# A change to a kernel

A Trainium2 kernel in raw Bass for eight cores. Each change is traced through the code before it is run; then its result is given, and at the end why.

## The inputs

From the reference program:

~~~python
D_MODEL = 1024
BATCH = 8
SEQ = 4096
DEPTH = 2
PLE_DIM = 256
N_MIXERS = 2
N_GLA_LAYERS = (DEPTH + 1) // 2
N_SWA_LAYERS = DEPTH // 2
GLA_HEADS = 4
GLA_DK = D_MODEL // 2 // GLA_HEADS
GLA_DV = D_MODEL // GLA_HEADS
GLA_LOWRANK = 16
GLA_TAU = 16.0
GLA_CHUNK = 64
GLA_IN_COLS = 2 * GLA_HEADS * GLA_DK + 2 * GLA_HEADS * GLA_DV + GLA_LOWRANK
SWA_HEAD_DIM = 64
SWA_Q_HEADS = D_MODEL // SWA_HEAD_DIM
SWA_KV_HEADS = 4
SWA_WINDOW = 128
SWA_BLOCK = 128
SWA_IN_COLS = (SWA_Q_HEADS + 2 * SWA_KV_HEADS) * SWA_HEAD_DIM
D_FF = 4 * D_MODEL
DEEPNORM_ALPHA = (2.0 * DEPTH) ** 0.25
DEEPNORM_BETA = (8.0 * DEPTH) ** -0.25
LN_EPS = 1e-5
RMS_EPS = 1e-5
kernel_name = 'hybrid_gla_swa_sink_deepnorm'
def setup_inputs(seed: int = 0) -> dict:
    key = jax.random.key(seed)
    ks = jax.random.split(key, 22)
    nrm = jax.random.normal
    f32 = jnp.float32
    D = D_MODEL
    x = nrm(ks[0], (BATCH, SEQ, D), f32)
    p = nrm(ks[1], (DEPTH, BATCH, SEQ, PLE_DIM), f32)
    gla_w_in = nrm(ks[2], (N_GLA_LAYERS, D, GLA_IN_COLS), f32) * D ** -0.5
    gla_w_gk_up = nrm(ks[3], (N_GLA_LAYERS, GLA_LOWRANK, GLA_HEADS * GLA_DK), f32) * GLA_LOWRANK ** -0.5
    gla_b_gk = 0.1 * nrm(ks[4], (N_GLA_LAYERS, GLA_HEADS * GLA_DK), f32)
    gla_norm_g = 1.0 + 0.02 * nrm(ks[5], (N_GLA_LAYERS, GLA_DV), f32)
    gla_w_out = nrm(ks[6], (N_GLA_LAYERS, GLA_HEADS * GLA_DV, D), f32) * (GLA_HEADS * GLA_DV) ** -0.5 * DEEPNORM_BETA
    swa_w_qkv = nrm(ks[7], (N_SWA_LAYERS, D, SWA_IN_COLS), f32) * D ** -0.5
    swa_b_qkv = 0.02 * nrm(ks[8], (N_SWA_LAYERS, SWA_IN_COLS), f32)
    swa_sinks = 0.5 * nrm(ks[9], (N_SWA_LAYERS, SWA_Q_HEADS), f32)
    swa_w_out = nrm(ks[10], (N_SWA_LAYERS, SWA_Q_HEADS * SWA_HEAD_DIM, D), f32) * (SWA_Q_HEADS * SWA_HEAD_DIM) ** -0.5 * DEEPNORM_BETA
    swa_b_out = 0.02 * nrm(ks[11], (N_SWA_LAYERS, D), f32)
    mlp_w_up = nrm(ks[12], (DEPTH, D, D_FF), f32) * D ** -0.5
    mlp_w_down = nrm(ks[13], (DEPTH, D_FF, D), f32) * D_FF ** -0.5 * DEEPNORM_BETA
    ln1_g = 1.0 + 0.02 * nrm(ks[14], (DEPTH, D), f32)
    ln1_b = 0.02 * nrm(ks[15], (DEPTH, D), f32)
    ln2_g = 1.0 + 0.02 * nrm(ks[16], (DEPTH, D), f32)
    ln2_b = 0.02 * nrm(ks[17], (DEPTH, D), f32)
    ple_w_proj = nrm(ks[18], (DEPTH, PLE_DIM, D), f32) * PLE_DIM ** -0.5
    ple_w_gate = nrm(ks[19], (DEPTH, D, D), f32) * D ** -0.5
    ple_b_gate = 0.02 * nrm(ks[20], (DEPTH, D), f32)
    return {'x': x, 'p': p,
            'gla_w_in': gla_w_in, 'gla_w_gk_up': gla_w_gk_up, 'gla_b_gk': gla_b_gk,
            'gla_norm_g': gla_norm_g, 'gla_w_out': gla_w_out,
            'swa_w_qkv': swa_w_qkv, 'swa_b_qkv': swa_b_qkv, 'swa_sinks': swa_sinks,
            'swa_w_out': swa_w_out, 'swa_b_out': swa_b_out,
            'mlp_w_up': mlp_w_up, 'mlp_w_down': mlp_w_down,
            'ln1_g': ln1_g, 'ln1_b': ln1_b, 'ln2_g': ln2_g, 'ln2_b': ln2_b,
            'ple_w_proj': ple_w_proj, 'ple_w_gate': ple_w_gate, 'ple_b_gate': ple_b_gate}
~~~

## The kernel

This version passes the check below. Parts that the changes do not touch are left out, as marked.

~~~python
from contextlib import ExitStack
import numpy as np
import concourse.bass as bass
import concourse.mybir as mybir
from concourse.bass_utils import run_bass_kernel_spmd
F32 = mybir.dt.float32
BF16 = mybir.dt.bfloat16
AF = mybir.ActivationFunctionType
ALU = mybir.AluOpType
ENGS = ["pe", "dve", "act", "pool", "sp"]
D = 1024
SEQ = 4096
NB = 8
G = 512
NT = G // 128
UW = 4096
ALPHA = float((2.0 * 2) ** 0.25)
LN_EPS = 1e-5
RMS_EPS = 1e-5
GLA_TAU = 16.0
# ... lines 21 to 26 stand in the diff
    count = [0]
    def __init__(self):
        self.i = None
# ... lines 30 to 38 stand in the diff
        self.writes = tuple(r.name if isinstance(r, Bank) else r for r in writes)
        self.dma_key = dma_key
# ... lines 41 to 46 stand in the diff
        self.ready = None
        self.rank = 0
        self.seq = 0
        self.token = None
        self.signal = False
        self.clock = None
        self.waits = None
        self.t0 = 0.0
        self.t1 = 0.0
class Until:
    def __init__(self, ready):
        self.ready = ready
# ... lines 59 to 65 stand in the diff
        self.ops = {e: [] for e in ENGS}
        self.last_w = {}
        self.readers = {}
        self.order = []
        self.free = {e: 0.0 for e in ENGS}
        self.dma_free = 0.0
        self.bank_free = {b: 0.0 for b in range(nbanks)}
        self.bank_users = {b: [] for b in range(nbanks)}
# ... lines 74 to 79 stand in the diff
                o.deps[id(w)] = w
            if r.startswith("ps"):
                for rd in self.readers.get(r, ()):
                    o.soft[id(rd)] = rd
        for r in o.writes:
            w = self.last_w.get(r)
            if w is not None:
                o.deps[id(w)] = w
            for rd in self.readers.get(r, ()):
                o.deps[id(rd)] = rd
        for r in o.reads:
            self.readers.setdefault(r, []).append(o)
        for r in o.writes:
            self.last_w[r] = o
# ... lines 94 to 96 left out
    def dep_time(self, o, eng):
        t = 0.0
        for ds in (o.deps, o.soft):
            for d in ds.values():
                e = d.t1 + (0.0 if d.eng == eng and d.dma_key is None else self.HOP)
# ... lines 102 to 104 left out
    def start_of(self, o):
        if o.ready is None:
            for ds in (o.deps, o.soft):
                for d in ds.values():
                    if not d.done:
                        return None
            for d in o.after:
                if not d.done:
                    return None
            o.ready = [(f, self.dep_time(o, f[0])) for f in o.forms]
        bank_t = 0.0
        if o.fill:
            if len(self.bank_free) < len(o.fill):
                return None
            bank_t = sorted(self.bank_free.values())[len(o.fill) - 1] + self.HOP
        best = None
        for f, t in o.ready:
            s = max(t, bank_t, self.free[f[0]])
            if best is None or s + f[2] < best[0]:
                best = (s + f[2], s, f)
        o.eng, o.fn, o.cost = best[2]
        return best[1]
    def commit(self, o, t0):
        for b in o.fill:
            i = min(self.bank_free, key=lambda k: (self.bank_free[k], k))
            del self.bank_free[i]
            b.i = i
            for u in self.bank_users[i]:
                o.deps[id(u)] = u
            self.bank_users[i] = []
        o.t0 = t0
        if o.dma_key is not None:
            self.free[o.eng] = t0 + 0.06
            self.dma_free = max(self.dma_free, t0) + o.cost / self.DMA_RATE
            o.t1 = self.dma_free + self.DMA_LAT
        else:
            self.free[o.eng] = t0 + o.cost
# ... lines 142 to 147 stand in the diff
                if u is not None:
                    us[id(u)] = u
            self.bank_users[b.i] = list(us.values())
        self.ops[o.eng].append(o)
        self.order.append(o)
    def op(self, eng, fn, reads=(), writes=(), cost=0.2, dma_key=None):
        o = Op([(eng, fn, cost)], reads, writes, dma_key)
        self.name(o)
        self.commit(o, self.start_of(o))
        return o
    def add(self, gen, rank, early=0.0):
        self.streams.append([rank, gen, None, [], early, False])
    def run(self):
        while True:
            moved = True
            while moved:
                moved = False
                for s in self.streams:
                    while not s[5] and len(s[3]) < self.WINDOW:
                        if s[2] is None:
# ... lines 168 to 173 left out
                        if isinstance(rq, Until):
                            if not rq.ready():
                                break
                        else:
                            self.name(rq)
                            s[3].append(rq)
# ... lines 180 to 182 left out
            for s in self.streams:
                behind = False
                for o in s[3]:
# ... lines 186 to 192 left out
                    key = (t, o.rank, s[0], o.seq)
# ... lines 194 to 202 left out
    def plan(self):
        for o in self.order:
            deps = dict(o.deps)
# ... lines 206 to 212 left out
        for o in self.order:
            if o.dma_key is not None:
                key = "d_" + str(o.dma_key)
                counts[key] = counts.get(key, 0) + 16
                o.token = (key, counts[key])
            elif o.signal:
                key = "e_" + o.eng
# ... lines 220 to 255 left out
    def emit_engine(self, eng, h, sems):
        for o in self.ops[eng]:
# ... lines 258 to 260 left out
            if o.token is not None:
                k, v = o.token
                ins.then_inc(sems[k], 16 if o.dma_key is not None else 1)
class Ring:
    def __init__(self, name, slots, units):
        self.name = name
        self.slots = slots
        self.units = units
        self.loaded = 0
        self.taken = 0
        self.used = set()
# ... lines 272 to 296 left out
L0_N = 26
L1_UNITS = dict(q=0, kv=2, wo=3, up=5, dn=13, gt=21)
L1_N = 23
UNITS = (L0_UNITS, L1_UNITS)
NU = L0_N + L1_N
# ... lines 302 to 304 left out
def prep_shared(inp):
# ... lines 306 to 321 left out
    wpj = np.stack([_tm(f(inp["ple_w_proj"][l]), 512) for l in range(2)])
# ... lines 323 to 336 left out
    for l in range(2):
        for nm in ("ln1_g", "ln1_b", "ln2_g", "ln2_b"):
            cols.append(f(inp[nm][l]).reshape(8, 128).T)
    small = np.ascontiguousarray(np.concatenate(cols, axis=1))
    assert small.shape[1] == SM_W, small.shape
    bgr = np.ascontiguousarray(f(inp["ple_b_gate"]))
    return dict(ws=ws, wpj=wpj, lnr=lnr, bor=bor, wgl=wgl, wgu=wgu, small=small, bgr=bgr)
def prep_core(x, p):
    T = x.shape[0]
    ng = T // G
    xt = np.ascontiguousarray(x.reshape(ng, G, 8, 128).transpose(0, 3, 2, 1)).reshape(ng, 128, 8 * G)
    pt = np.ascontiguousarray(p.reshape(2, ng, G, 2, 128).transpose(0, 1, 4, 3, 2)).reshape(2, ng, 128, 2 * G)
    return dict(x=np.ascontiguousarray(x), xt=xt, pt=pt)
def job_of(j):
    return (j // 4) * 2 + (j % 2), (j // 2) % 2
def build_nc(n_groups=8):
    T = n_groups * G
    NJ = 2 * n_groups
    nc = bass.Bass("TRN2", target_bir_lowering=False, dynamic_dma_scratch_size=8192)
    x_d = nc.dram_tensor("x", [T, D], F32, kind="ExternalInput").ap()
    xt_d = nc.dram_tensor("xt", [n_groups, 128, 8 * G], F32, kind="ExternalInput").ap()
    pt_d = nc.dram_tensor("pt", [2, n_groups, 128, 2 * G], F32, kind="ExternalInput").ap()
    ws_d = nc.dram_tensor("ws", [NU, 128, UW], F32, kind="ExternalInput").ap()
    wpj_d = nc.dram_tensor("wpj", [2, 128, 2048], F32, kind="ExternalInput").ap()
    lnr_d = nc.dram_tensor("lnr", [4, 128, 2 * D], F32, kind="ExternalInput").ap()
    bor_d = nc.dram_tensor("bor", [128, D], F32, kind="ExternalInput").ap()
    wgl_d = nc.dram_tensor("wgl", [128, 128], F32, kind="ExternalInput").ap()
    wgu_d = nc.dram_tensor("wgu", [16, 512], F32, kind="ExternalInput").ap()
    sm_d = nc.dram_tensor("small", [128, SM_W], F32, kind="ExternalInput").ap()
# ... lines 366 to 371 stand in the diff
    with st:
        def sb(name, shape, dt):
            return st.enter_context(nc.sbuf_tensor(name, shape, dt))
        h_tok = [sb(f"h{c}", [128, NT, D], F32) for c in range(2)]
        xT = [sb(f"xT{c}", [128, 8, G], BF16) for c in range(2)]
        hid = sb("hid", [128, 32, G], BF16)
        mring = [sb(f"mring{i}", [128, UW], BF16) for i in range(3)]
        sring = [sb(f"sring{i}", [128, UW], BF16) for i in range(3)]
        NAR = 33
        ar = sb("ar", [128, NAR * 512], BF16)
        fbuf = [sb(f"fbuf{i}", [128, G], F32) for i in range(4)]
        tmpa = [sb(f"tmpa{i}", [128, G], F32) for i in range(2)]
        lnr = sb("lnr_sb", [128, 2, D], F32)
        xnb = sb("xnb", [128, NT, D], BF16)
        S_f = sb("S_f", [128, 4, 256], F32)
        S_b = [sb(f"S_b{i}", [128, 4, 256], BF16) for i in range(2)]
        pT = sb("pT", [128, 2, G], BF16)
        wpj = sb("wpj_sb", [128, 2048], BF16)
# ... lines 390 to 397 left out
        rmask = sb("rmask", [128, G], BF16)
        nbgk = sb("nbgk", [128, 4], F32)
        esink = sb("esink", [128, 8], F32)
        mv = [sb(f"mv{c}", [128, NT, 2], F32) for c in range(2)]
        bst = [sb(f"bst{c}", [128, NT, 12], F32) for c in range(2)]
        lnv = [sb(f"lnv{c}", [128, NT], F32) for c in range(2)]
        rstd = [sb(f"rstd{c}", [128, NT], F32) for c in range(2)]
        nmr = [sb(f"nmr{c}", [128, NT], F32) for c in range(2)]
        ebl = sb("ebl", [128, 4, NT], F32)
# ... lines 407 to 413 left out
        def hn(c, t, hs=(0, 1)):
            return [f"h{c}_{t}_{hf}" for hf in hs]
        def xn(c, ts=range(NT), kcs=range(8)):
            return [f"xT{c}_{t}_{kc}" for t in ts for kc in kcs]
        qtT = [blk(hd) for hd in range(4)]
        ktT = [blk(4 + hd) for hd in range(4)]
        A_Q, A_K, A_V, A_G, A_KH, A_KHT, A_A, A_GKL, A_OG = 0, 4, 8, 16, 24, 26, 28, 30, 31
        v_tok = lambda t, hd: ar[:, (A_V + t * 2) * 512 + hd * 256:(A_V + t * 2) * 512 + (hd + 1) * 256]
        og = ar[:, A_OG * 512:(A_OG + 2) * 512]
        gkl = ar[0:16, A_GKL * 512:(A_GKL + 1) * 512]
# ... lines 424 to 431 stand in the diff
        S.op("pool", lambda h: h.dma_start(out=wgl[:].rearrange("p k j -> p (k j)"), in_=wgl_d[:, :]), writes=["wgl"], dma_key="c1", cost=1e5)
        S.op("pool", lambda h: h.dma_start(out=wub[0:16, 0:512], in_=wgu_d[:, :]), writes=["wub"], dma_key="c2", cost=1e5)
        S.op("pool", lambda h: h.dma_start(out=wub[32:33, :], in_=bgr_d[0:1, :]), writes=["wub0"], dma_key="c3", cost=1e4)
        S.op("pool", lambda h: h.dma_start(out=wub[64:65, :], in_=bgr_d[1:2, :]), writes=["wub1"], dma_key="c4", cost=1e4)
        S.op("sp", lambda h: h.dma_start(out=lnr[:, 0, :], in_=bor_d[:, :]), writes=["lnr"], dma_key="c5", cost=5e5)
        S.op("dve", lambda h: h.memset(identb[:], 1.0), writes=["identb"])
        S.op("pool", lambda h: h.affine_select(out=identb[:], in_=identb[:], pattern=[[-1, 128]], compare_op=ALU.is_equal, fill=0.0, base=0, channel_multiplier=1), reads=["identb"], writes=["identb"])
        S.op("dve", lambda h: h.memset(onesb[:], 1.0), writes=["onesb"])
        S.op("dve", lambda h: h.memset(mask2[:], 1.0), writes=["mask2"])
        S.op("pool", lambda h: h.affine_select(out=mask2[:, 0, :], in_=mask2[:, 0, :], pattern=[[-1, 128]], compare_op=ALU.is_gt, fill=0.0, base=0, channel_multiplier=1), reads=["mask2"], writes=["mask2"])
        S.op("pool", lambda h: h.affine_select(out=mask2[:, 1, :], in_=mask2[:, 1, :], pattern=[[1, 128]], compare_op=ALU.is_ge, fill=0.0, base=0, channel_multiplier=-1), reads=["mask2"], writes=["mask2"])
        S.op("dve", lambda h: h.memset(rmask[:], 1.0), writes=["rmask"])
        for t in range(NT):
            S.op("dve", lambda h, t=t: h.memset(rmask[:, t * 128:t * 128 + 1], 0.0), reads=["rmask"], writes=["rmask"])
        S.op("dve", lambda h: h.memset(S_f[:], 0.0), writes=[f"S_f{hd}" for hd in range(4)])
        S.op("dve", lambda h: h.memset(S_b[0][:], 0.0), writes=[f"S_b0_{hd}" for hd in range(4)])
        S.op("dve", lambda h: h.memset(kT[:, :, 0:128], 0.0), writes=["kTp"])
        S.op("dve", lambda h: h.memset(v_sb[:, 0, :], 0.0), writes=["v0"])
        S.op("dve", lambda h: h.tensor_scalar(out=nbgk[:], in0=small[:, SM_BGK:SM_BGK + 4], scalar1=-1.0, scalar2=None, op0=ALU.mult), reads=["small"], writes=["nbgk"])
        S.op("act", lambda h: h.activation(out=esink[:], in_=small[:, SM_SNK:SM_SNK + 8], func=AF.Exp), reads=["small"], writes=["esink"])
        S.op("act", lambda h: h.mul(out=lnr[:, 1, :], in_=lnr[:, 0, :], mul=1.0 / ALPHA), reads=["lnr"], writes=["lnr"], cost=1.1)
        S.op("sp", lambda h: h.dma_start(out=bos_d[:, :], in_=lnr[:, 1, :]), reads=["lnr"], writes=["bos"], dma_key="c6", cost=5e5)
        turns = [("pre", 0), ("pre", 1)]
        for j in range(NJ):
            turns.append(("post", j))
            if j + 2 < NJ:
                turns.append(("pre", j + 2))
        state = {"turn": 0, "lnr": 0, "lnr_used": 0, "pT": 0, "pT_used": 0, "wpj": 0, "wpj_used": 0, "up": 0}
        hid_read = [-1] * 4
        munits, sunits, lnseq = [], [], []
        for j in range(NJ):
            layer = job_of(j)[1]
            U = UNITS[layer]
            munits += [(layer, U["up"] + i) for i in range(8)] + [(layer, U["dn"] + i) for i in range(8)]
        for kind, j in turns:
            layer = job_of(j)[1]
            U = UNITS[layer]
            if kind == "post":
                sunits += [(layer, U["gt"]), (layer, U["gt"] + 1)]
                lnseq.append(2 * layer + 1)
            elif layer == 0:
                sunits += [(0, u) for u in (2, 0, 1, 3, 4, 5, 6, 7)]
                lnseq.append(0)
            else:
                sunits += [(1, u) for u in (0, 1, 2, 3, 4)]
                lnseq += [-1, 2]
# ... lines 478 to 496 stand in the diff
            return (k,) + R.slot(k)
        def lnr_loader():
            for i, e in enumerate(lnseq):
                yield Until(lambda i=i: state["lnr_used"] >= i)
                if e < 0:
                    yield O("sp", lambda h: h.dma_start(out=lnr[:, 0, :], in_=bos_d[:, :]), ["bos"], ["lnr"], 5e5, dma_key="lnr")
                else:
                    yield O("sp", lambda h, e=e: h.dma_start(out=lnr[:].rearrange("p a d -> p (a d)"), in_=lnr_d[e]), [], ["lnr"], 1e6, dma_key="lnr")
                state["lnr"] = i + 1
# ... lines 506 to 521 stand in the diff
            def f(h):
                for kc in range(8):
                    ins = h.matmul(ps[b.i][:], lhsT=wt[:, (m * 8 + kc) * 128:(m * 8 + kc + 1) * 128], rhs=xT[c][:, kc, :], start=(kc == 0), stop=(kc == 7))
                return ins
            return mmul(b, [wres] + xn(c), 1.71, f)
        def tm_op(b, wt, wres, t, c):
            def f(h):
                for kc in range(8):
                    ins = h.matmul(ps[b.i][:], lhsT=xT[c][:, kc, t * 128:(t + 1) * 128], rhs=wt[:, kc * 512:(kc + 1) * 512], start=(kc == 0), stop=(kc == 7))
                return ins
            return mmul(b, [wres] + xn(c, [t]), 1.71, f)
        def copy_op(out, in_, reads, writes, n=1.0, drop=()):
            return either([("act", lambda h: h.copy(out=out, in_=in_()), 0.6 * n), ("dve", lambda h: h.tensor_copy(out=out, in_=in_()), 0.66 * n)], reads, writes, drop)
        def ln_stats(c, t):
            for hf in range(2):
                yield O("dve", lambda h, hf=hf: h.bn_stats(out=bst[c][:, t, hf * 6:(hf + 1) * 6], in_=h_tok[c][:, t, hf * 512:(hf + 1) * 512]),
                        hn(c, t, [hf]), [f"bst{c}_{t}_{hf}"], 0.69)
            yield O("dve", lambda h: h.bn_aggr(out=mv[c][:, t, :], in_=bst[c][:, t, :]), [f"bst{c}_{t}_0", f"bst{c}_{t}_1"], [f"mv{c}_{t}"], 0.21)
# ... lines 540 to 549 stand in the diff
                for t in range(NT):
                    def f(h, t=t, bb=bb, half=half):
                        for i in range(4):
                            kc = half * 4 + i
                            ins = h.transpose(psb[bb[i // 2].i][:, (i % 2) * 512 + t * 128:(i % 2) * 512 + (t + 1) * 128], xnb[:, t, kc * 128:(kc + 1) * 128], identb[:])
                        return ins
                    yield O("pe", f, [f"xnb{t}", "identb"], bb, 0.3, fill=bb if t == 0 else ())
                for i in range(4):
# ... lines 558 to 562 left out
                    fa = lambda h, kc=kc, b=b, cs=cs, g_ap=g_ap, b_ap=b_ap: h.activation(out=xT[c][:, kc, :], in_=psb[b.i][:, cs], func=AF.Identity, scale=g_ap, bias=b_ap)
                    fv = lambda h, kc=kc, b=b, cs=cs, g_ap=g_ap, b_ap=b_ap: h.tensor_scalar(out=xT[c][:, kc, :], in0=psb[b.i][:, cs], scalar1=g_ap, scalar2=b_ap, op0=ALU.mult, op1=ALU.add)
                    yield either([("act", fa, 0.75), ("dve", fv, 0.55)], [b, "small"], xn(c, kcs=[kc]), drop=[b] if i % 2 == 1 else ())
        def ln_residual(c, i):
            yield Until(lambda: state["lnr"] > i)
            for t in range(NT):
                yield O("act", lambda h, t=t: h.activation(out=h_tok[c][:, t, :], in_=h_tok[c][:, t, :], func=AF.Identity, scale=rstd[c][:, t:t + 1], bias=nmr[c][:, t:t + 1]),
                        hn(c, t) + [f"rstd{c}_{t}", f"nmr{c}_{t}"], hn(c, t), 1.2)
                yield O("pool", lambda h, t=t: h.tensor_tensor(out=h_tok[c][:, t, :], in0=h_tok[c][:, t, :], in1=lnr[:, 0, :], op=ALU.mult), hn(c, t) + ["lnr"], hn(c, t), 2.45)
                yield O("pool", lambda h, t=t: h.tensor_tensor(out=h_tok[c][:, t, :], in0=h_tok[c][:, t, :], in1=lnr[:, 1, :], op=ALU.add), hn(c, t) + ["lnr"], hn(c, t), 2.45)
            state["lnr_used"] = i + 1
        def residual_add(c, t, half, b):
            sl = slice(half * 512, (half + 1) * 512)
            return O("dve", lambda h: h.scalar_tensor_tensor(out=h_tok[c][:, t, sl], in0=h_tok[c][:, t, sl], scalar=ALPHA, in1=ps[b.i][:], op0=ALU.mult, op1=ALU.add),
                     [b] + hn(c, t, [half]), hn(c, t, [half]), 0.68, drop=[b])
# ... lines 578 to 589 left out
        def pre0(c, g):
# ... lines 591 to 601 left out
            def chain(hd):
                X, E = fbuf[(hd % 2) * 2], fbuf[(hd % 2) * 2 + 1]
                xn, en = f"fb{(hd % 2) * 2}", f"fb{(hd % 2) * 2 + 1}"
# ... lines 605 to 619 left out
            def qk(hd, wq, wk):
                X, E = fbuf[(hd % 2) * 2], fbuf[(hd % 2) * 2 + 1]
                xn, en = f"fb{(hd % 2) * 2}", f"fb{(hd % 2) * 2 + 1}"
# ... lines 623 to 657 left out
            def stage_ab(t):
# ... lines 659 to 677 left out
                yield copy_op(blk(A_KH + pi), lambda b=b: psb[b.i][:, 0:512], [b], an(A_KH + pi), 0.8, drop=[b])
            def stage_cd(t):
# ... lines 680 to 682 left out
                sr, srn = S_b[tg % 2], f"S_b{tg % 2}_"
                sw, swn = S_b[(tg + 1) % 2], f"S_b{(tg + 1) % 2}_"
                bo = []
                for half in range(2):
                    b = Bank()
                    bo.append(b)
                    def f(h, b=b, half=half):
                        for q_ in range(2):
                            hd = half * 2 + q_
                            cs = slice(q_ * 256, q_ * 256 + 256)
# ... lines 693 to 695 left out
                    yield mmul(b, an(A_Q + half * 2, 2) + [f"{srn}{half * 2}", f"{srn}{half * 2 + 1}"] + an(A_A + pi) + an(A_V + 2 * t + half), 0.45, f, after=gates)
                for half in range(2):
                    b = Bank()
                    def f(h, b=b, half=half):
                        for q_ in range(2):
                            hd = half * 2 + q_
                            ins = h.matmul(ps[b.i][:, q_ * 256:(q_ + 1) * 256], lhsT=blk(A_KH + pi)[:, hd * 128:(hd + 1) * 128], rhs=v_tok(t, hd), start=True, stop=True)
                        return ins
                    yield mmul(b, an(A_KH + pi) + an(A_V + 2 * t + half), 0.25, f)
                    for q_ in range(2):
                        hd = half * 2 + q_
                        yield O("dve", lambda h, b=b, hd=hd, q_=q_: h.scalar_tensor_tensor(out=sw[:, hd, :], in0=S_f[:, hd, :], scalar=ebl[:, hd, t:t + 1], in1=ps[b.i][:, q_ * 256:(q_ + 1) * 256], op0=ALU.mult, op1=ALU.add),
                                [b, f"ebl{hd}", f"S_f{hd}"], [f"{swn}{hd}"], 0.48)
# ... lines 709 to 715 stand in the diff
                    yield O("act", lambda h, b=b, cs=cs, hd=hd: h.activation(out=blk(A_GKL)[:, 0:256], in_=ps[b.i][:, cs], func=AF.Square, accum_out=ssq[:, hd:hd + 1]), [b], an(A_GKL) + [f"ssq{hd}"], 0.58)
                yield O("act", lambda h: h.activation(out=lns[:], in_=ssq[:], func=AF.Ln, bias=RMS_EPS, scale=1.0 / 256.0), [f"ssq{hd}" for hd in range(4)], ["lns"], 0.2)
                yield O("act", lambda h: h.activation(out=rinv[:], in_=lns[:], func=AF.Exp, scale=-0.5, bias=HALF_LN), ["lns"], ["rinv"], 0.2)
                return bo
            def stage_og(t, bo):
                ts = slice(t * 128, (t + 1) * 128)
                for hd in range(4):
                    b = bo[hd // 2]
                    cs = slice((hd % 2) * 256, (hd % 2) * 256 + 256)
                    yield O("dve", lambda h, b=b, cs=cs, hd=hd: h.scalar_tensor_tensor(out=og[:, hd * 256:(hd + 1) * 256], in0=ps[b.i][:, cs], scalar=rinv[:, hd:hd + 1],
                                                                                        in1=ar[:, (A_G + 2 * t) * 512 + hd * 256:(A_G + 2 * t) * 512 + (hd + 1) * 256], op0=ALU.mult, op1=ALU.mult),
                                [b, "rinv"] + an(A_G + 2 * t + hd // 2), an(A_OG + hd // 2, 1, [hd % 2 * 2, hd % 2 * 2 + 1]), 0.48, drop=[b] if hd % 2 == 1 else ())
# ... lines 728 to 732 left out
                yield mmul(b, an(A_OG, 2) + ["identb"], 0.5, f)
                yield copy_op(xT[c][:, :, ts], lambda b=b: psb[b.i][:, 0:1024].rearrange("p (k i) -> p k i", k=8), [b], xn(c, [t]), 1.6, drop=[b])
            w2 = []
            yield from stage_ab(0)
            for t in range(NT):
                bo = yield from stage_cd(t)
                if t + 1 < NT:
                    yield from stage_ab(t + 1)
# ... lines 741 to 746 stand in the diff
            yield from wo_tile(c, NT - 1, w2)
            yield from ln_norm(c, NT - 1)
            yield from ln_transpose(c, SM_LNC)
            yield from ln_residual(c, li)
        def pre1(c, g):
            li = lnctr[0]
            lnctr[0] += 2
            U = L1_UNITS
            yield Until(lambda: state["lnr"] > li)
            for t in range(NT):
                yield O("pool", lambda h, t=t: h.tensor_tensor(out=h_tok[c][:, t, :], in0=h_tok[c][:, t, :], in1=lnr[:, 0, :], op=ALU.add), hn(c, t) + ["lnr"], hn(c, t), 2.45)
            state["lnr_used"] = li + 1
            for uq in range(2):
                k, wt, wres = yield from want(RS, 1, U["q"] + uq)
                for m in range(4):
# ... lines 762 to 764 left out
                    yield O("dve", lambda h, b=b, cc=cc: h.tensor_scalar(out=blk(cc), in0=ps[b.i][:], scalar1=small[:, SM_BQ + cc:SM_BQ + cc + 1], scalar2=0.125, op0=ALU.add, op1=ALU.mult),
                                [b, "small"], an(cc), 0.75, drop=[b])
                RS.used.add(k)
            k, wt, wres = yield from want(RS, 1, U["kv"])
            for m in range(2):
                b = Bank()
                yield fm_op(b, wt, wres, m, c)
                yield O("act", lambda h, b=b, m=m: h.activation(out=kT[:, m, 128:128 + G], in_=ps[b.i][:], func=AF.Identity, bias=small[:, SM_BK + m:SM_BK + m + 1], scale=1.0),
                            [b, "small"], [f"kT{m}"], 0.69, drop=[b])
            for t in range(NT):
                b = Bank()
                def f(h, b=b, t=t, wt=wt):
                    for kc in range(8):
                        ins = h.matmul(ps[b.i][:, 0:256], lhsT=xT[c][:, kc, t * 128:(t + 1) * 128], rhs=wt[:, 2048 + kc * 256:2048 + (kc + 1) * 256], start=(kc == 0), stop=(kc == 7))
# ... lines 779 to 832 left out
            for u in range(NUN + 1):
# ... lines 834 to 837 left out
                if u == 2:
                    for half in range(2):
                        w2.append((yield from want(RS, 1, U["wo"] + half)))
                if u >= 4 and u % 2 == 0:
                    yield from wo_tile(c, u // 2 - 2, w2)
            yield O("pool", lambda h: h.tensor_copy(out=kT[:, :, 0:128], in_=kT[:, :, G:G + 128]), ["kT0", "kT1"], ["kTp", "kT0", "kT1"], 0.5)
# ... lines 844 to 848 left out
        def mlp(c, j, layer):
            U = UNITS[layer]
            yield Until(lambda: state["up"] == j)
            ups = []
            for u in range(8):
                k, wt, wres = yield from want(RM, layer, U["up"] + u)
                for m in range(4):
                    mi = u * 4 + m
                    if m == 0 and u % 2 == 0:
                        yield Until(lambda u=u: hid_read[u // 2] >= j - 1)
                    b = Bank()
                    o = fm_op(b, wt, wres, m, c)
                    o.rank = MLP
# ... lines 862 to 870 stand in the diff
                for uu in range(4):
                    k, wt, wres = yield from want(RM, layer, U["dn"] + half * 4 + uu)
                    if half == 1 and uu == 3:
                        state["up"] = j + 1
                    for t in range(NT):
                        def f(h, b=banks[t], uu=uu, t=t, wt=wt):
                            for kc in range(8):
                                kk = uu * 8 + kc
                                ins = h.matmul(ps[b.i][:], lhsT=hid[:, kk, t * 128:(t + 1) * 128], rhs=wt[:, kc * 512:(kc + 1) * 512], start=(kk == 0), stop=(kk == 31))
                            return ins
                        o = O("pe", f, [wres] + [f"hid{uu * 8 + kc}" for kc in range(8)], [banks[t]], 1.71, fill=[banks[t]] if uu == 0 else (), after=ups if uu == 0 else ())
                        o.rank = MLP
                        yield o
                    RM.used.add(k)
# ... lines 885 to 890 left out
        def post(c, j, g, layer):
            li = lnctr[0]
            lnctr[0] += 1
            U = UNITS[layer]
            for t in range(NT):
                yield from ln_norm(c, t)
            yield from ln_transpose(c, SM_LNC + layer * 32 + 16)
            yield from ln_residual(c, li)
            w2 = []
            for half in range(2):
                w2.append((yield from want(RS, layer, U["gt"] + half)))
            yield Until(lambda: state["pT"] > j)
            br = 32 * (layer + 1)
            for t in range(NT):
                for half in range(2):
# ... lines 906 to 910 left out
                    def f(h, b=b, wt=wt, half=half, t=t):
                        for kc in range(8):
                            h.matmul(ps[b.i][:], lhsT=xT[c][:, kc, t * 128:(t + 1) * 128], rhs=wt[:, kc * 512:(kc + 1) * 512], start=(kc == 0), stop=False)
                        return h.matmul(ps[b.i][:], lhsT=onesb[br:br + 1, :], rhs=wub[br:br + 1, half * 512:(half + 1) * 512], start=False, stop=True)
                    yield mmul(b, [wres, "onesb", f"wub{layer}"] + xn(c, [t]), 1.95, f)
                    yield O("act", lambda h, b=b, sg=sg: h.activation(out=sg[:], in_=ps[b.i][:], func=AF.Tanh, scale=0.5), [b], [sn], 0.6, drop=[b])
                    b = Bank()
                    def f2(h, b=b, half=half, t=t):
                        for k2 in range(2):
                            ins = h.matmul(ps[b.i][:], lhsT=pT[:, k2, t * 128:(t + 1) * 128], rhs=wpj[:, (half * 2 + k2) * 512:(half * 2 + k2 + 1) * 512], start=(k2 == 0), stop=(k2 == 1))
                        return ins
                    yield mmul(b, ["wpj", "pT"], 0.45, f2)
                    yield O("dve", lambda h, b=b, sg=sg: h.scalar_tensor_tensor(out=sg[:], in0=sg[:], scalar=1.0, in1=ps[b.i][:], op0=ALU.add, op1=ALU.mult), [sn, b], [sn], 0.68, drop=[b])
                    yield O("dve", lambda h, sg=sg, t=t, hs=hs: h.scalar_tensor_tensor(out=h_tok[c][:, t, hs], in0=sg[:], scalar=0.5, in1=h_tok[c][:, t, hs], op0=ALU.mult, op1=ALU.add), [sn] + hn(c, t, [half]), hn(c, t, [half]), 0.9)
                if t == NT - 1:
                    for k, wt, wres in w2:
                        RS.used.add(k)
                    state["pT_used"] = j + 1
                if layer == 0:
                    yield copy_op(xnb[:, t, :], lambda t=t: h_tok[c][:, t, :], hn(c, t), [f"xnb{t}"], 1.4)
                    b = Bank()
                    def f3(h, b=b, t=t):
                        for kc in range(8):
                            ins = h.transpose(psb[b.i][:, kc * 128:(kc + 1) * 128], xnb[:, t, kc * 128:(kc + 1) * 128], identb[:])
                        return ins
                    yield mmul(b, [f"xnb{t}", "identb"], 0.5, f3)
                    yield copy_op(xT[c][:, :, t * 128:(t + 1) * 128], lambda b=b: psb[b.i][:, 0:1024].rearrange("p (k i) -> p k i", k=8), [b], xn(c, [t]), 1.6, drop=[b])
                else:
                    yield O("sp", lambda h, t=t: h.dma_start(out=y_d[g * G + t * 128:g * G + (t + 1) * 128, :], in_=h_tok[c][:, t, :]), hn(c, t), [f"y{c}_{t}"], 5e5, dma_key=f"y{c}_{t}")
        def my_turn(kind, j):
# ... lines 941 to 948 stand in the diff
                yield from (pre0(c, g) if layer == 0 else pre1(c, g))
                state["turn"] += 1
                yield from mlp(c, j, layer)
                yield from my_turn("post", j)
                yield from post(c, j, g, layer)
                if layer == 1 and j + 2 < NJ:
                    gn, _ = job_of(j + 2)
                    yield from load_x(c, gn)
# ... lines 957 to 968 stand in the diff
        sems = {k: st.enter_context(nc.semaphore(k)) for k in keys}
        with nc.Block() as block:
            @block.tensor
            def _(h):
                S.emit_engine("pe", h, sems)
            @block.vector
            def _(h):
                S.emit_engine("dve", h, sems)
            @block.scalar
            def _(h):
                S.emit_engine("act", h, sems)
            @block.gpsimd
            def _(h):
                S.emit_engine("pool", h, sems)
            @block.sync
            def _(h):
                S.emit_engine("sp", h, sems)
    return nc
def kernel(**inputs):
# ... lines 988 to 990 left out
    nc = build_nc(SEQ // G)
    in_maps = []
    for c in range(NB):
        m = dict(shared)
        m.update(prep_core(x[c], p[:, c]))
        in_maps.append(m)
    res = run_bass_kernel_spmd(nc, in_maps, core_ids=list(range(NB)))
    return np.stack([r["y"] for r in res.results], axis=0).astype(np.float32)
~~~

## The check

Each version is built for the chip and then run in the instruction-level simulator with its race detector on. The run must end, and the outputs must be finite and agree with the reference within bounds. A version can fail by a data race, a semaphore race, a deadlock, NaN or inf, wrong values, a read of memory that it has not written, or a refusal by the build. The simulator fills memory that was never written with NaN and refuses most reads of bytes that still belong to an earlier tile.

## Change 1, to the kernel above

~~~diff
--- before.py
+++ after.py
@@ -21,6 +21,7 @@
 HALF_LN = -0.6931471805599453
 QSCALE = float(128 ** -0.5)
 MLP = 1
+CAST = 2.4e6
 INF = 1e30
 class Bank:
     __slots__ = ("i", "name")
@@ -30,9 +31,9 @@
         Bank.count[0] += 1
         self.name = f"ps#{Bank.count[0]}"
 class Op:
-    __slots__ = ("forms", "eng", "fn", "cost", "reads", "writes", "dma_key", "fill", "drop", "after", "deps", "soft", "done",
+    __slots__ = ("forms", "eng", "fn", "cost", "reads", "writes", "dma_key", "fill", "drop", "after", "also", "deps", "soft", "done",
                  "ready", "rank", "seq", "token", "signal", "clock", "waits", "t0", "t1")
-    def __init__(self, forms, reads, writes, dma_key=None, fill=(), drop=(), after=()):
+    def __init__(self, forms, reads, writes, dma_key=None, fill=(), drop=(), after=(), also=()):
         self.forms = forms
         self.eng, self.fn, self.cost = forms[0]
         self.reads = tuple(r.name if isinstance(r, Bank) else r for r in reads)
@@ -41,6 +42,7 @@
         self.fill = tuple(fill)
         self.drop = tuple(drop)
         self.after = tuple(after)
+        self.also = tuple(also)
         self.deps = {}
         self.soft = {}
         self.done = False
@@ -59,7 +61,7 @@
 class Sched:
     HOP = 0.10
     DMA_LAT = 2.0
-    DMA_RATE = 190e3
+    DMA_RATE = 350e3
     WINDOW = 120
     SPARE = 4
     def __init__(self, nbanks=8):
@@ -74,6 +76,8 @@
         self.streams = []
         self.seq = 0
     def name(self, o):
+        for d in o.also:
+            o.deps[id(d)] = d
         for r in o.reads:
             w = self.last_w.get(r)
             if w is not None:
@@ -142,6 +146,7 @@
             o.t1 = t0 + o.cost + (0.2 if o.eng == "pe" else 0.05)
         o.done = True
         for b in o.drop:
+            assert b.i not in self.bank_free
             self.bank_free[b.i] = o.t1
             us = {}
             for u in [self.last_w.get(b.name)] + self.readers.get(b.name, []):
@@ -366,6 +371,7 @@
     bgr_d = nc.dram_tensor("bgr", [2, D], F32, kind="ExternalInput").ap()
     y_d = nc.dram_tensor("y", [T, D], F32, kind="ExternalOutput").ap()
     wsb_d = nc.dram_tensor("wsb", [NU, 128, UW], BF16).ap()
+    xtb_d = nc.dram_tensor("xtb", [n_groups, 128, 8 * G], BF16).ap()
     bos_d = nc.dram_tensor("bos", [128, D], F32).ap()
     S = Sched()
     st = ExitStack()
@@ -424,8 +430,8 @@
         A_PT = 8
         ps = [st.enter_context(nc.psum_tensor(f"ps{i}", [128, 512], F32)) for i in range(8)]
         psb = [p_[:].bitcast(BF16) for p_ in ps]
-        def O(eng, fn, reads, writes, cost, dma_key=None, fill=(), drop=(), after=()):
-            return Op([(eng, fn, cost)], reads, writes, dma_key, fill, drop, after)
+        def O(eng, fn, reads, writes, cost, dma_key=None, fill=(), drop=(), after=(), also=()):
+            return Op([(eng, fn, cost)], reads, writes, dma_key, fill, drop, after, also)
         def either(forms, reads, writes, drop=()):
             return Op(forms, reads, writes, drop=drop)
         S.op("sp", lambda h: h.dma_start(out=small[:], in_=sm_d[:, :]), writes=["small"], dma_key="c0", cost=3e5)
@@ -478,19 +484,42 @@
         RM = Ring("mring", mring, munits)
         RS = Ring("sring", sring, sunits)
         cast_done = set()
+        loads = {"mring": [], "sring": []}
+        bg = [L0_N + L1_UNITS["up"] + i for i in range(16)]
         def loader(R):
+            mine = loads[R.name]
             for k, (layer, u) in enumerate(R.units):
                 yield Until(lambda k=k: R.may_load(k))
                 buf, res = R.slot(k)
                 uid = u + (L0_N if layer else 0)
+                also = []
+                if R is RM and k < 3:
+                    yield Until(lambda: len(loads["sring"]) > 6)
+                    also = [loads["sring"][6]]
+                if uid in bg:
+                    cast_done.add(uid)
+                    yield Until(lambda uid=uid: f"wsb{uid}" in S.last_w)
                 if uid not in cast_done:
                     cast_done.add(uid)
-                    yield O("pool", lambda h, buf=buf, uid=uid: h.dma_start(out=buf[:], in_=ws_d[uid]), [], [res], 2.0e6, dma_key="c" + res)
+                    o = O("pool", lambda h, buf=buf, uid=uid: h.dma_start(out=buf[:], in_=ws_d[uid]), [], [res], CAST, dma_key="c" + res, also=also)
+                    mine.append(o)
+                    yield o
                     R.loaded = k + 1
-                    yield O("sp", lambda h, buf=buf, uid=uid: h.dma_start(out=wsb_d[uid], in_=buf[:]), [res], [f"wsb{uid}"], 1.0e6, dma_key="b" + res)
+                    yield O("sp", lambda h, buf=buf, uid=uid: h.dma_start(out=wsb_d[uid], in_=buf[:]), [res], [f"wsb{uid}"], 1.05e6, dma_key="b" + res)
                 else:
-                    yield O("sp", lambda h, buf=buf, uid=uid: h.dma_start(out=buf[:], in_=wsb_d[uid]), [f"wsb{uid}"], [res], 1.05e6, dma_key="l" + res)
+                    o = O("sp", lambda h, buf=buf, uid=uid: h.dma_start(out=buf[:], in_=wsb_d[uid]), [f"wsb{uid}"], [res], 1.05e6, dma_key="l" + res)
+                    mine.append(o)
+                    yield o
                     R.loaded = k + 1
+        def caster():
+            todo = [(16 + (3 * i) // 2, i % 2, f"wsb{uid}", wsb_d[uid], ws_d[uid]) for i, uid in enumerate(bg)]
+            for j in range(2, NJ):
+                g, layer = job_of(j)
+                if layer == 0:
+                    todo.append((16 * (j - 2) - 10, 2 + g % 2, f"xtb{g}", xtb_d[g], xt_d[g]))
+            for at, key, name, dst, src in sorted(todo, key=lambda e: e[0]):
+                yield Until(lambda at=at: len(loads["mring"]) > at)
+                yield O("pool", lambda h, dst=dst, src=src: h.dma_start(out=dst, in_=src), [], [name], CAST, dma_key=f"x{key}", also=[loads["mring"][at]])
         def want(R, layer, u):
             k = R.take(layer, u)
             yield Until(lambda: R.loaded > k)
@@ -506,16 +535,26 @@
         def p_loader():
             for j in range(NJ):
                 g, layer = job_of(j)
-                yield Until(lambda j=j: state["pT_used"] >= j)
+                yield Until(lambda j=j: state["pT_used"] >= j and len(loads["sring"]) > 5)
+                late = loads["sring"][5:6] if j == 0 else ()
                 if j % 2 == 0:
-                    yield O("pool", lambda h, layer=layer: h.dma_start(out=wpj[:], in_=wpj_d[layer]), [], ["wpj"], 1e6, dma_key="wpj")
-                yield O("pool", lambda h, layer=layer, g=g: h.dma_start(out=pT[:].rearrange("p k t -> p (k t)"), in_=pt_d[layer, g]), [], ["pT"], 5e5, dma_key="pT")
+                    yield O("pool", lambda h, layer=layer: h.dma_start(out=wpj[:], in_=wpj_d[layer]), [], ["wpj"], 1e6, dma_key="wpj", also=late)
+                yield O("pool", lambda h, layer=layer, g=g: h.dma_start(out=pT[:].rearrange("p k t -> p (k t)"), in_=pt_d[layer, g]), [], ["pT"], 5e5, dma_key="pT", also=late)
                 state["pT"] = j + 1
         def load_x(c, g):
-            yield O("pool", lambda h: h.dma_start(out=xT[c][:].rearrange("p k t -> p (k t)"), in_=xt_d[g]), [], xn(c), 2e6, dma_key=f"xT{c}")
+            if g < 2:
+                yield O("pool", lambda h: h.dma_start(out=xT[c][:].rearrange("p k t -> p (k t)"), in_=xt_d[g]), [], xn(c), CAST, dma_key=f"xT{c}", also=loads["sring"][1:2] if g else ())
+            else:
+                yield O("sp", lambda h: h.dma_start(out=xT[c][:].rearrange("p k t -> p (k t)"), in_=xtb_d[g]), [f"xtb{g}"], xn(c), 1.05e6, dma_key=f"xT{c}")
         def load_h(c, g):
+            late = ()
+            if g < 2:
+                yield Until(lambda: len(loads["sring"]) > 4 + 2 * g)
+                late = loads["sring"][4 + 2 * g:5 + 2 * g]
             for t in range(NT):
-                yield O("sp", lambda h, t=t: h.dma_start(out=h_tok[c][:, t, :], in_=x_d[g * G + t * 128:g * G + (t + 1) * 128, :]), [], hn(c, t), 5e5, dma_key=f"h{c}_{t}")
+                yield O("sp", lambda h, t=t: h.dma_start(out=h_tok[c][:, t, :], in_=x_d[g * G + t * 128:g * G + (t + 1) * 128, :]), [], hn(c, t), 5e5, dma_key=f"h{c}_{t}", also=late)
+            h_named.add(g)
+        h_named = set()
         def mmul(b, reads, n, f, after=()):
             return O("pe", f, reads, [b], n, fill=[b], after=after)
         def fm_op(b, wt, wres, m, c):
@@ -540,10 +579,11 @@
             yield O("act", lambda h: h.activation(out=lnv[c][:, t:t + 1], in_=mv[c][:, t, 1:2], func=AF.Ln, bias=LN_EPS, scale=1.0), [f"mv{c}_{t}"], [f"lnv{c}_{t}"], 0.2)
             yield O("act", lambda h: h.activation(out=rstd[c][:, t:t + 1], in_=lnv[c][:, t:t + 1], func=AF.Exp, scale=-0.5), [f"lnv{c}_{t}"], [f"rstd{c}_{t}"], 0.2)
         def ln_norm(c, t):
-            yield O("dve", lambda h: h.tensor_scalar(out=xnb[:, t, :], in0=h_tok[c][:, t, :], scalar1=mv[c][:, t, 0:1], scalar2=rstd[c][:, t:t + 1], op0=ALU.subtract, op1=ALU.mult),
-                    hn(c, t) + [f"mv{c}_{t}", f"rstd{c}_{t}"], [f"xnb{t}"], 0.8)
             yield O("dve", lambda h: h.tensor_scalar(out=nmr[c][:, t:t + 1], in0=mv[c][:, t, 0:1], scalar1=rstd[c][:, t:t + 1], scalar2=-1.0, op0=ALU.mult, op1=ALU.mult),
                     [f"mv{c}_{t}", f"rstd{c}_{t}"], [f"nmr{c}_{t}"], 0.2)
+            fv = lambda h: h.tensor_scalar(out=xnb[:, t, :], in0=h_tok[c][:, t, :], scalar1=mv[c][:, t, 0:1], scalar2=rstd[c][:, t:t + 1], op0=ALU.subtract, op1=ALU.mult)
+            fa = lambda h: h.activation(out=xnb[:, t, :], in_=h_tok[c][:, t, :], func=AF.Identity, scale=rstd[c][:, t:t + 1], bias=nmr[c][:, t:t + 1])
+            yield either([("dve", fv, 1.0), ("act", fa, 1.23)], hn(c, t) + [f"mv{c}_{t}", f"rstd{c}_{t}", f"nmr{c}_{t}"], [f"xnb{t}"])
         def ln_transpose(c, col):
             for half in range(2):
                 bb = [Bank(), Bank()]
@@ -709,7 +749,7 @@
                     for q_ in range(2):
                         hd = half * 2 + q_
                         yield O("dve", lambda h, b=b, hd=hd, q_=q_: h.scalar_tensor_tensor(out=S_f[:, hd, :], in0=S_f[:, hd, :], scalar=ebl[:, hd, t:t + 1], in1=ps[b.i][:, q_ * 256:(q_ + 1) * 256], op0=ALU.mult, op1=ALU.add),
-                                    [b, f"ebl{hd}", f"S_f{hd}"], [f"S_f{hd}"], 0.48, drop=[b])
+                                    [b, f"ebl{hd}", f"S_f{hd}"], [f"S_f{hd}"], 0.48, drop=[b] if q_ else ())
                 for hd in range(4):
                     b = bo[hd // 2]
                     cs = slice((hd % 2) * 256, (hd % 2) * 256 + 256)
@@ -741,6 +781,7 @@
                 if t == 1:
                     for half in range(2):
                         w2.append((yield from want(RS, 0, U["wo"] + half)))
+                    yield Until(lambda: g in h_named)
                 yield from stage_og(t, bo)
                 if t > 0:
                     yield from wo_tile(c, t - 1, w2)
@@ -862,9 +903,10 @@
                     ups.append(o)
                     yield o
                     i = mi % len(tmpa)
-                    yield O("act", lambda h, b=b, i=i: h.activation(out=tmpa[i][:], in_=ps[b.i][:], func=AF.Relu), [b], [f"tmpa{i}"], 0.6, drop=[b])
-                    fq = lambda h, i=i, mi=mi: h.tensor_tensor(out=hid[:, mi, :], in0=tmpa[i][:], in1=tmpa[i][:], op=ALU.mult)
-                    yield either([("dve", fq, 0.88), ("pool", fq, 1.04)], [f"tmpa{i}"], [f"hid{mi}"])
+                    yield O("act", lambda h, b=b, i=i: h.activation(out=tmpa[i][:], in_=ps[b.i][:], func=AF.Relu), [b], [f"tmpa{i}"], 0.6)
+                    fs = lambda h, i=i, mi=mi: h.activation(out=hid[:, mi, :], in_=tmpa[i][:], func=AF.Square)
+                    fq = lambda h, b=b, i=i, mi=mi: h.tensor_tensor(out=hid[:, mi, :], in0=tmpa[i][:], in1=ps[b.i][:], op=ALU.mult)
+                    yield either([("act", fs, 0.63), ("dve", fq, 0.69)], [f"tmpa{i}", b], [f"hid{mi}"], drop=[b])
                 RM.used.add(k)
             for half in range(2):
                 banks = [Bank() for t in range(NT)]
@@ -941,8 +983,9 @@
             yield Until(lambda: turns[state["turn"]] == (kind, j))
         def chain_stream(c):
             g0, _ = job_of(c)
+            if c:
+                yield Until(lambda: len(loads["sring"]) > 2)
             yield from load_x(c, g0)
-            yield from load_h(c, g0)
             for j in range(c, NJ, 2):
                 g, layer = job_of(j)
                 yield from my_turn("pre", j)
@@ -957,12 +1000,15 @@
                     yield from load_h(c, gn)
                 state["turn"] += 1
         turns.append(None)
-        S.add(loader(RM), 0)
+        S.add(chain_stream(0), 0)
         S.add(loader(RS), 1)
-        S.add(lnr_loader(), 2)
-        S.add(p_loader(), 3)
-        S.add(chain_stream(0), 4)
-        S.add(chain_stream(1), 5)
+        S.add(chain_stream(1), 2)
+        S.add(loader(RM), 3)
+        S.add(lnr_loader(), 4)
+        S.add(p_loader(), 5)
+        S.add(caster(), 6)
+        S.add(load_h(0, 0), 7)
+        S.add(load_h(1, 1), 8)
         S.run()
         S.op("sp", lambda h: None, reads=[f"y{c}_{t}" for c in range(2) for t in range(NT)])
         keys = S.plan()
~~~

### Trace

1. The hunks, in order.
- `CAST` is a cost constant.
- `Op` gains `also`, which `name` copies into `deps`.
- `DMA_RATE` changes.
- `commit` asserts that a dropped bank is not already free.
- `xtb_d` is a new DRAM scratch in bf16.
- `loader` records its loads, skips the cast for the 16 layer-1 MLP units (`bg`), and delays the first three mring loads.
- `caster` casts DRAM to DRAM on keys `x0` to `x3`.
- `p_loader`, `load_x` and `load_h` take later starts, and `load_x` reads `xtb{g}` for g >= 2.
- `ln_norm` offers an ACT form of xnb.
- The S_f update drops its bank once.
- `pre0` waits for `h_named`.
- The MLP square reads PSUM on DVE or tmpa on ACT.
- The streams are reordered.

2. `also` and deadlock. `start_of` returns None while a dep is not done, and each queue receives ops in commit order, so every edge points backward. Could an `also` op be unnamed? `mine.append(o)` is followed at once by `yield o`, and the consumers test the list length first. The emitted order therefore holds no cycle.

3. Can the scheduler stall? The first mring loads wait for sring load 6. With three slots that load needs sring unit 3 to be used, and `pre0(0)` uses it without any MLP weights. `load_h(0,0)` waits for sring load 4 and `load_h(1,1)` for load 6; both loads fall within the first `pre0`. The Until on `h_named` stands at t == 1, before the first `wo_tile`. For g >= 2, `load_h` runs in the chain before the next pre. No stall appears.

4. Are the `bg` units named before they are read? Jobs 0 and 1 are layer 0, so mring units 0 to 31 are layer 0 and unit 32+i reads bg[i]. Cast i stands at 16+(3i)//2: 16, 17, 19, 20, ..., 38. For i=0 that is 16 < 32; for i=8, 28 < 40; for i=15, 38 < 47. The loader's Until on `S.last_w` closes it.

5. Is `xtb{g}` named before `load_x`? For job j the cast stands at 16(j-2)-10: j=4 gives 22, j=5 gives 38, j=8 gives 86, j=13 gives 166. `load_x` for j follows the post of j-2, whose MLP takes units from 16(j-2) on. These are 32, 48, 96 and 176, each past the threshold. The write of `xtb{g}` is registered, and the read gets a dependency on it.

6. Bytes and legality. `xtb_d[g]` is [128, 4096] in bf16, written from fp32 on the pool queue; a cast needs SWDGE, and this is SWDGE. The SP copy into xT is bf16 to bf16. SBUF does not grow. The MLP form `tmpa * ps` has one PSUM input and yields relu(x)*x = relu(x)^2; the ACT form squares tmpa. Both match the old value.

7. PSUM drops. The relu no longer drops; the square does, and it depends on the relu through `tmpa`. So the bank is freed after both. The S_f pair now drops on q_ = 1. Could q_ = 1 commit first? No: both read the bank, so `name` gives the second a `soft` dependency on the first, and `start_of` returns None for it until the first is done. Nothing printed favours the second. The double free of the old form is gone, so the new assert is not met there.

8. `ln_norm`. `nmr` = -mean*rstd is yielded first and listed in the reads of xnb. The ACT form gives h*rstd - mean*rstd, the same function. The ACT read of `nmr` waits for DVE by that name.

9. Semaphores of `load_x`. Key `xT{c}` is now used from pool and later from SP. The SP load writes xn(c), so it follows all readers of the earlier data, and those waited for the pool load. The increments are ordered. The Trainium skill's DMA page tells authors to dedicate a semaphore, but does not say that one may not serve two issuing queues once the first use has finished.

10. Semaphores of `xtb`. Keys x2 and x3 alternate with g. For g=2 and g=4 (thresholds 22 and 86), mring load 86 reuses the slot of unit 83. That unit is read by PE after job 4's matmuls, which waited for xT, which waited for xtb2. Ordered.

11. Semaphores of the `bg` casts. Key `x{i % 2}`: casts 0, 2, 4, ..., 14 share `d_x0`, with tokens 16, 32, ..., 128. Cast 0 waits for mring load 16 and cast 2 for mring load 19. Does anything make cast 2 wait for cast 0? Its reads are empty, its write is another name, and `also=[loads["mring"][19]]` is a layer-0 load. That load reads a wsb copy which the job-0 write-backs produced and waits for the readers of load 16. None of these waits for cast 0. The first wait on cast 0 is in load 32.

12. The middle and end. Cast 11 stands at 32, so load 32 brings in cast 0. Cast 13 stands at 35, and load 35 waits for cast 3, with no link to cast 11. Cast 15 stands at 38, and load 38 waits for cast 6. The sharing is unordered throughout.

13. What the wait sees. Load 32 on SP needs `d_x0 >= 16` for cast 0, while casts 2, 4, 6, 8 and 10 (thresholds 19, 22, 25, 28, 31) may already be issued. The Trainium skill's DMA page states that two DMAs in flight on one semaphore can fill the count before the first has landed, and that neither queue nor engine orders their completion. So the wait can be met by another cast's increments.

14. Could hidden code chain DMAs of one key? The printed `commit` and `name` do not. The token loop in `plan` only adds 16 per key. The first loop of `plan` begins with no per-key record. Lines 220 to 255 are left out and cannot be judged. Every older key was ordered already by its own resource, among them `c`+res, `b`+res, `l`+res, pT, lnr, and y through its name. By estimated time a cast takes about 7 us plus latency, against three mring units of roughly 7 us each of PE work, so the counts would normally arrive in order. That is timing, not an ordering.

15. Weighing. The dataflow, the naming thresholds, the bank drops and the operands close. What stays open is the shared `d_x0`/`d_x1` among casts that nothing printed orders. The waits in loads 32 and up can be met by different increments, and a race detector should report that before any value goes wrong. The forecast is a semaphore race; the unseen wait planner, or a detector that treats one queue as ordered, leaves room for a pass.

Verdict before the run: it fails with a semaphore race (chance of passing: 42 in 100).

### Result

The version failed with a semaphore race.

~~~text
SemaphoreRace: SP (I-29633) waits for semaphore $136 d_x0 >= 48, which can be met by Pool (I-28547) (incremented it to 48) and also by Pool (I-28587) (incremented it to 96): on hardware the wait may pass after either.
~~~

## Trying a fix

Steps 11 to 13 found this. The wait `d_x0 >= 48` is mring load 36 for `bg[4]`, the third even cast; the increment to 96 is the sixth, `bg[10]`. Separate keys per background cast make the count unambiguous; the `xtb` keys, ordered by step 10, move clear of them.

~~~diff
--- before.py
+++ after.py
@@ -513,9 +513,9 @@
                     R.loaded = k + 1
         def caster():
-            todo = [(16 + (3 * i) // 2, i % 2, f"wsb{uid}", wsb_d[uid], ws_d[uid]) for i, uid in enumerate(bg)]
+            todo = [(16 + (3 * i) // 2, i, f"wsb{uid}", wsb_d[uid], ws_d[uid]) for i, uid in enumerate(bg)]
             for j in range(2, NJ):
                 g, layer = job_of(j)
                 if layer == 0:
-                    todo.append((16 * (j - 2) - 10, 2 + g % 2, f"xtb{g}", xtb_d[g], xt_d[g]))
+                    todo.append((16 * (j - 2) - 10, 16 + g % 2, f"xtb{g}", xtb_d[g], xt_d[g]))
             for at, key, name, dst, src in sorted(todo, key=lambda e: e[0]):
                 yield Until(lambda at=at: len(loads["mring"]) > at)
~~~

Keys `x0` to `x15` now serve one cast each, so a wait for 16 can be met by that cast alone. Keys `x16` and `x17` keep the ordered `xtb` sharing. The patch adds 14 semaphores; the printed keys then come to about 70, below the 256 on the core, of which some are reserved. No dependency or threshold changes. The remaining risk is another semaphore or data race that the first report hid. Chance of passing: 85 in 100.

The patched version stopped with an error in the simulator.

~~~text
RuntimeError: Attempt to update semaphore #154 d_xT0 but it's being used by a software dma
~~~

### A second try, on top of the first

The `d_x0` race is no longer reported; the run now stops at another fault, likely hidden by that report. The message says that `d_xT0` is updated while it belongs to a software DMA. In `load_x`, groups 0 and 1 load xT on `pool` with key `xT{c}`, and from group 2 on the change issues the load on `sp`, a hardware DMA, with the same key. Before the change every such load was on `pool`. Group 2 is the first on chain 0, which gives `d_xT0`; group 3 would do the same to `d_xT1`. Step 9 found the increments ordered, but the simulator binds the semaphore to one kind of DMA. The `sp` branch needs its own key per chain. Moving that load to `pool` would undo part of the change. The other printed keys are each used from one engine.

~~~diff
--- before.py
+++ after.py
@@ -546,5 +546,5 @@
                 yield O("pool", lambda h: h.dma_start(out=xT[c][:].rearrange("p k t -> p (k t)"), in_=xt_d[g]), [], xn(c), CAST, dma_key=f"xT{c}", also=loads["sring"][1:2] if g else ())
             else:
-                yield O("sp", lambda h: h.dma_start(out=xT[c][:].rearrange("p k t -> p (k t)"), in_=xtb_d[g]), [f"xtb{g}"], xn(c), 1.05e6, dma_key=f"xT{c}")
+                yield O("sp", lambda h: h.dma_start(out=xT[c][:].rearrange("p k t -> p (k t)"), in_=xtb_d[g]), [f"xtb{g}"], xn(c), 1.05e6, dma_key=f"xL{c}")
         def load_h(c, g):
             late = ()
~~~

`d_xT0` and `d_xT1` now count only the pool loads of groups 0 and 1, and `d_xL0` and `d_xL1` only the SP loads. Successive SP loads of one chain are ordered through the readers of `xn(c)`, so each count stays exact. Two more semaphores fit. No dependency changes. What may remain is a fault later in the run, in parts that the stop kept from executing. Chance of passing: 86 in 100.

The patched version passed the check.

The patched version passed the check; it was not run on a chip. The run of the first patch no longer reported `d_x0`, and the run of the second no longer stopped at `d_xT0`. Both patches cure their faults by separate semaphores, 14 and then 2 more, without added order; the overlap of the casts and the SP loads of xT stay. Keys `x16` and `x17` still rest on the order of step 10, and no run tested `d_xT1` alone.

## Why change 1 failed

The race is decided by the message's rule, a wait that either of two increments may meet. Cast 10 waits only for `loads["mring"][31]`, a layer-0 load that does not depend on cast 4. The wait for 48 does not count cast 10, whose increment is ordered neither after that wait nor after the increments that it counts. The Trainium skill's DMA page backs the rule: DMAs in flight on one semaphore fill each other's counts, and a shared queue does not order completion. A chip is harmed too: the count can be reached while part of cast 4 has not landed, and the load can then copy `wsb_d` bytes not yet written. Before the change these units were cast into ring slots with key `"c" + res`, and the next cast into a slot waited for the readers of the last.

The second fault has another rule, from the run of the first patch: the simulator refuses an update of a semaphore in use by software DMA from a hardware DMA, even where the increments are ordered. Before the change every xT load was issued from `pool`. The runs do not show what a chip does there. The second patch answers that refusal: it changes neither the data moved nor the order of the loads.

The trace in hindsight. The forecast was right about the first failure, and by the real cause: steps 11 and 13 decided it.

Step 12 is false in "The sharing is unordered throughout". Cast 13 waits for load 35, which waits for cast 3 on the same `d_x1`; likewise cast 12 (threshold 34) follows load 34 and so cast 2 on `d_x0`. Only part of the sharing is unordered.

Step 9 saw that key `xT{c}` serves pool and then SP, but let it pass because the increments are ordered. The run of the first patch shows that order is not enough: the simulator refused that use. The patched version passed with a separate key for the SP loads.

The first result settles step 14's doubt: no unseen code chained all the casts of one key. Why the report names 48 and not load 32's wait for 16 is not shown.

To carry over. When a change adds DMAs that rotate over a few semaphores, check for each wait on one of them that every increment it does not count is ordered, by a chain of dependencies and not by timing, after the wait or after the increments that it counts; a threshold on another load's progress gives such an order only where that load itself is ordered after the wait or after those increments, by its dependencies or by its place in its engine's queue. When a change moves a DMA from the pool queue to SP, give it a semaphore that no pool DMA uses, even where the increments are ordered.
